# A change to a kernel

A Trainium2 kernel in Tile. Each change is traced through the code before it is run; then its result is given, and at the end why.

## The inputs

From the reference program:

~~~python
D_MODEL = 1024
BATCH = 1
SEQ = 256
DEPTH = 2
CTX_LEN = 256
GRID_W = 64
HEAD_DIM = D_MODEL // 16
N_FOURIER_GROUPS = 4
N_NA_HEADS = 4
N_GLA_HEADS = 4
N_GQA_HEADS = 4
N_GQA_KV_HEADS = 2
GQA_GROUP = N_GQA_HEADS // N_GQA_KV_HEADS
GLA_DK = HEAD_DIM // 2
GLA_DV = HEAD_DIM
GLA_GATE_RANK = 16
GLA_TAU = 16.0
GLA_CHUNK = 64
NA_ROWS = 8
NA_COLS = 16
Q_BLOCK = 128
D_FF = 256 * ((8 * D_MODEL // 3 + 255) // 256)
ROPE_THETA = 10000.0
EPS = 1e-6
N_MOD = 9
W_FOURIER = N_FOURIER_GROUPS * HEAD_DIM
W_NA = N_NA_HEADS * HEAD_DIM
W_GLA = N_GLA_HEADS * GLA_DV
W_GQA = N_GQA_HEADS * HEAD_DIM
D_MIX = W_FOURIER + W_NA + W_GLA + W_GQA
D_IN = sum(w for _, w in IN_LAYOUT)
MEM_LEN = 256
ROPE_THETA_2 = 500000.0
MLA_HEADS = 8
MLA_NOPE = 64
MLA_ROPE = 32
MLA_V = 64
MLA_Q_LORA = 384
MLA_KV_LORA = 256
DIFF_HEADS = 8
DIFF_D = 64
DIFF_ROT = DIFF_D // 4
MEM_HEADS = 4
MEM_HD = 128
N_BRANCH = 3
D_FF_2 = 4 * D_MODEL
DEEPNORM_ALPHA = (2 * DEPTH) ** 0.25
LN_EPS = 1e-5
def setup_inputs(seed=0):
    out = dict(first_inputs(seed))
    for name, value in second_inputs(seed + 1).items():
        if name != "x":
            out[name + "_2"] = value
    return out
def setup_inputs(seed=0):
    import zlib
    import numpy as np
    out = dict(_drawn_inputs(seed))
    spreads = {}
    factors = {'na_q_norm': 8.0,
     'na_k_norm': 8.0,
     'na_rpb': 8.0,
     'gla_w_gate_f': 3.041,
     'gla_b_gate_f': 8.0,
     'gla_w_gate_b': 3.152,
     'gla_b_gate_b': 8.0,
     'gla_norm': 3.786,
     'gqa_q_norm': 8.0,
     'gqa_k_norm': 8.0,
     'b_gate_2': 8.0,
     'mla_q_norm_2': 8.0,
     'mla_kv_norm_2': 8.0,
     'diff_subln_2': 8.0}
    for name, (base, spread) in spreads.items():
        noise = np.random.default_rng([zlib.crc32(name.encode()), seed]).standard_normal(out[name].shape)
        drawn = base * np.exp(spread * noise) if base else spread * noise
        out[name] = jnp.asarray(drawn.astype(out[name].dtype))
    for name, factor in factors.items():
        out[name] = (out[name] * factor).astype(out[name].dtype)
    return out
~~~

## The kernel

This version passes the check below. Parts that the changes do not touch are left out, as marked.

~~~python
import math
from contextlib import ExitStack
from itertools import islice
from types import SimpleNamespace
import numpy as np
import concourse.bacc as bacc
import concourse.bass as bass
import concourse.tile as tile
from concourse import mybir
from concourse.bass_utils import run_bass_kernel_spmd
F32 = mybir.dt.float32
F32R = mybir.dt.float32r
I32 = mybir.dt.int32
U8 = mybir.dt.uint8
AF = mybir.ActivationFunctionType
ALU = mybir.AluOpType
AX = mybir.AxisListType
PSUM = bass.MemoryType.PSUM
P = 128
D = 1024
KD = D // P
S = 256
DEPTH = 2
D_FF = 2816
NFF = D_FF // P
D_IN = 2336
N_IN = 7328
D_FF2 = 4096
NFF2 = D_FF2 // P
EPS = 1e-6
LN_EPS = 1e-5
ALPHA = (2 * DEPTH) ** 0.25
OFF = dict(fourier=0, na_q=256, na_k=512, na_v=768, gla_qk=1024, gla_v=1280, gla_r=1536,
           gates=1792, gqa_q=1824, gqa_kv=2080)
OFF2 = dict(c=0, dq=672, dk=1696, dv=2720, mq=3744, gates=4256)
LEVELS = [16, 8, 4, 2]
NMASK = len(LEVELS) + 1
ORDER = [('gla_in', 99), ('na_in', 99), ('na', 99), ('gla', 99), ('gqa_in', 99), ('gate', 99), ('gla_out', 99), ('gqa', 99), ('fourier', 99)]
MIX = (2, 3, 4, 5, 6, 7, 0, 1)
CST = {}
def _cst_layout():
    o = 0
    for name, w in (("ident", 128), ("oD", 128), ("eps", 2), ("hm", 4), ("inv", 4), ("b64", 128), ("one", 1)):
        CST[name] = (o, o + w)
        o += w
    return o
FILL = ((4, 1, ()), (4, 1, ()), (4, 1, ()), (4, 1, ()), (2, 2, ()), (1, 2, (0,)), (0, 1, (1,)), (1, 0, (2,)))
TAIL = 1
NCST = _cst_layout()
FST = {"bcs": (0, 256), "cl": (256, 768), "sl": (768, 1280)}
# ... lines 51 to 55 left out
def build(nc, tc, A, out, tap=None, upto=99):
    tap = tap or (lambda *a: None)
    with ExitStack() as ctx:
        _build(ctx, nc, tc, A, out, tap, upto)
def _build(ctx, nc, tc, A, out, tap, upto):
    act = nc.scalar.activation
    V = nc.vector
    newest = [None]
    def mm(*args, **kw):
        newest[0] = nc.tensor.matmul(*args, **kw)
        return newest[0]
    pool = lambda name, bufs=1, c=ctx, **k: c.enter_context(tc.tile_pool(name=name, bufs=bufs, **k))
    cp = pool("cp")
    wp = pool("wp", 1)
    pp = pool("pp", space=PSUM)
    BANKS = dict(mm=3, s=2, pt=1, po=1, pl=1)
    def PM(name, tag="mm"):
        return pp.tile([P, 512], F32, name=name, tag=tag, bufs=BANKS[tag])
    cst = cp.tile([P, NCST], F32, name="cst")
    first = CST["eps"][1]
    nc.sync.dma_start(out=cst[:, :first], in_=A["cst"][:, :first])
    C = {k: cst[:, a:b] for k, (a, b) in CST.items()}
    eps6, eps5 = C["eps"][:, 0:1], C["eps"][:, 1:2]
    vec2 = cp.tile([P, DEPTH, NV2], F32, name="vec2")
    fst = cp.tile([P, 1280], F32, name="fst")
    nlam = cp.tile([P, DEPTH], F32, name="nlam")
    x_all = cp.tile([P, KD, S], F32, name="x_all")
    xx = [x_all[:, d] for d in range(KD)]
    both = lambda t: t.unsqueeze(1).to_broadcast([P, 2, S])
    r2 = lambda t: t.rearrange("p (a b) -> p a b", b=256)
    r4 = lambda t: t.rearrange("p (a b) -> p a b", b=512)
    WB, HB = 4, 4
    loaded = []
    def raw_panel(srcs, n, new=lambda: wp.tile([P, 1024], F32, name="w", tag="w", bufs=WB)):
        out = []
        for src in srcs:
            kc = src.shape[0] // P
            k0, step = 0, kc
            while k0 < kc:
# ... lines 95 to 98 left out
                w = w[:, : (k1 - k0) * n].rearrange("p (k n) -> p k n", n=n)
                loaded.append(nc.sync.dma_start(out=w, in_=src[k0 * P:k1 * P].rearrange("(k p) n -> p k n", p=P)))
                out.append(w)
                k0 = k1
        return out
    def split(src, hi, lo):
        act(out=hi, in_=src, func=AF.Copy)
        V.tensor_tensor(out=lo, in0=src, in1=hi.bitcast(F32), op=ALU.subtract)
    def biased_split(src, b, hi, lo):
        act(out=hi, in_=src, func=AF.Identity, bias=b)
        V.scalar_tensor_tensor(out=lo, in0=src, scalar=b, in1=hi.bitcast(F32), op0=ALU.add, op1=ALU.subtract)
    WIDE, NARROW, MOVING = 8, 24, 36
    MOVING2 = (4, 12, 16, 20, 24, 28, 32, 40, 44, 48, 52, 56)
    LATE = 28
    def panel(*srcs, off=WIDE):
        n = srcs[0].shape[1]
        hs, ls = [], []
        for w in raw_panel(srcs, n):
            kc = w.shape[1]
            t = wp.tile([P, 2112], F32R, name="whl", tag="whl", bufs=HB)
            h, o = (t[:, a:a + kc * n].rearrange("p (k n) -> p k n", n=n) for a in (off, off + 1024))
            split(w, h, o)
            for k in range(kc):
                hs.append(h[:, k])
                ls.append(o[:, k])
        return hs, ls
    def panel_apart(tp, src):
        tags = iter(("P", "P", "PT", "PT", "P", "PT", "d2", "d2"))
        part = lambda name: tp.tile([P, 512], F32R, name=name, tag=(t := next(tags)), bufs=2 if t == "d2" else 3)
        hs, ls = [], []
        for w in raw_panel([src], 256):
            for i in (0, 2):
                h, o = r2(part("fh")), r2(part("fl"))
                split(w[:, i:i + 2], h, o)
                hs += [h[:, 0], h[:, 1]]
                ls += [o[:, 0], o[:, 1]]
        return hs, ls
    def mm3(ps, terms):
        n = len(terms)
        for i, (lh, ll, rh, rl) in enumerate(terms):
            mm(ps, lh, rh, start=i == 0, stop=False)
            mm(ps, lh, rl, start=False, stop=False)
            mm(ps, ll, rh, start=False, stop=i == n - 1)
    def lin_T(ps, pan, sel, H, c0, c1, step=512):
        ph, pl = pan
        for c in range(c0, c1, step):
            e = min(c1, c + step)
            mm3(ps[:, c - c0:e - c0], [(sel(ph[k]), sel(pl[k]), H[0][k][:, c:e], H[1][k][:, c:e])
                                       for k in range(len(H[0]))])
    def lin_tok(ps, pan, sel, H, t0):
        ph, pl = pan
        mm3(ps, [(H[0][k][:, t0:t0 + P], H[1][k][:, t0:t0 + P], sel(ph[k]), sel(pl[k]))
                 for k in range(len(H[0]))])
    def cols(a, b):
        return lambda x: x[:, a:b]
    order = mybir.DependencyInfo(mybir.DependencyClass.NoSync, mybir.DependencyReason.DATA)
    behind = lambda i, j: tc.add_manual_dep(i.ins, j.ins.name, order, reason="order")
    tables = {"others": [], "load": None}
    def other_table(ins):
        tables["others"].append(ins)
    def ln_exp_table():
        if tables["others"]:
            ld = nc.scalar.preload_act_table_set("natural_log_exp_and_others")
            for i in tables["others"][-4:]:
                tc.add_manual_dep(ld.ins, i.ins.name, order, reason="table set")
            tables["others"], tables["load"] = [], ld
    def ln(**kw):
        i = act(func=AF.Ln, **kw)
        if tables["load"] is not None:
            tc.add_manual_dep(i.ins, tables["load"].ins.name, order, reason="table set")
        return i
    def log_sigmoid(ps, n, m, tp, biases=(0.0,)):
        e = tp.tile([P, 512], F32, name="lse", tag="lse", bufs=2)[:, :n]
        w = n // len(biases)
        for i, b in enumerate(biases):
            o = slice(i * w, i * w + w)
            act(out=e[:, o], in_=ps[:, o], func=AF.Abs, bias=b)
            V.tensor_scalar(out=m[:, o], in0=ps[:, o], scalar1=b, scalar2=0.0, op0=ALU.add, op1=ALU.min)
        act(out=e, in_=e, func=AF.Exp, scale=-1.0)
        ln(out=e, in_=e, bias=1.0)
        V.tensor_tensor(out=m, in0=m, in1=e, op=ALU.subtract)
    def rs_tiles(tp):
        return [tp.tile([P, 512], F32, name=n, tag="rs", bufs=2) for n in ("rsy", "rst")]
    def rstd(p, tiles, eps=EPS):
        n = p.shape[-1]
        y, t = (i[:, :n] for i in tiles)
        ln(out=y, in_=p, bias=eps6 if eps == EPS else eps5)
        act(out=y, in_=y, func=AF.Exp, scale=-0.5)
        act(out=t, in_=y, func=AF.Square)
        V.scalar_tensor_tensor(out=t, in0=p, scalar=eps, in1=t, op0=ALU.add, op1=ALU.mult)
        V.scalar_tensor_tensor(out=t, in0=t, scalar=-3.0, in1=y, op0=ALU.add, op1=ALU.mult)
        return t
    flow = []
    def scores(parts, tp, bias=None, after=None):
# ... lines 193 to 205 left out
        nm = tp.tile([P, 2], F32, name="nm", tag="nm", bufs=6)[:, :m]
        sm = tp.tile([P, 2], F32, name="sm", tag="sm", bufs=6)[:, :m]
        V.tensor_reduce(out=nm, in_=s[:, :o].rearrange("p (m n) -> p m n", m=m), axis=AX.X, op=ALU.max, negate=True)
        p = tp.tile([P, 512], F32, name="p", tag="P", bufs=3)
# ... lines 210 to 212 left out
        V.reciprocal(out=sm, in_=sm)
        return p, sm, n
    def transposed(p, nb, tp, after=None):
        pt = PM("pt", "pt")
        for b in range(nb):
            newest[0] = nc.tensor.transpose(pt[:, b * P:(b + 1) * P], p[:, b * P:(b + 1) * P], C["ident"])
            if b == 0 and after:
                behind(newest[0], after)
        o = tp.tile([P, 512], F32, name="pts", tag="PT", bufs=3)
        act(out=o[:, : nb * P], in_=pt[:, : nb * P], func=AF.Copy)
        return o
    def weights(parts, tp, bias=None):
        p, r, n = scores(parts, tp, bias)
        for j in range(len(parts)):
            w = slice(j * n, j * n + n)
            V.tensor_scalar(out=p[:, w], in0=p[:, w], scalar1=r[:, j:j + 1], scalar2=None, op0=ALU.mult)
        return transposed(p, len(parts) * n // P, tp)
    def mem_keys(panels, M, t0, dst):
        for c, pn in enumerate(panels):
            ps = PM("pmk")
            for j in range(2):
                lin_T(ps[:, j * 256:j * 256 + 256], pn, cols(j * P, j * P + P), M, t0, t0 + 256)
            act(out=dst[:, c * 512:c * 512 + 512], in_=ps, func=AF.Copy)
    def mem_values(l, M, t0, dst):
        for c in range(2):
            pn = panel(A["mem_w_kv_2"][l][:, 512 + c * 256:768 + c * 256], off=MOVING2[2 * l + c])
            ps = PM("pmv")
            for tb in range(2):
                lin_tok(ps[:, tb * 256:tb * 256 + 256], pn, cols(0, 256), M, t0 + tb * P)
            act(out=r2(dst).rearrange("p (t c) n -> p t c n", c=2)[:, :, c], in_=r2(ps), func=AF.Copy)
    c1 = ExitStack()
    bp = c1.enter_context(tc.tile_pool(name="bp", bufs=1))
    z_all = cp.tile([P, KD, S], F32, name="z_all")
    zz = [z_all[:, d] for d in range(KD)]
    seqs = (x_all, z_all)
    axial = bp.tile([P, 512], F32, name="axial")
    vec1 = bp.tile([P, DEPTH, NV1], F32, name="vec1")
    nc.gpsimd.dma_start(out=vec1, in_=A["vec1"])
    bmod = bp.tile([P, DEPTH, 72], F32, name="bmod")
    nc.gpsimd.dma_start(out=bmod, in_=A["b_mod"])
    wg = bp.tile([P, DEPTH, 2, P], F32, name="wg")
    masks = bp.tile([P, NMASK, 32], U8, name="masks")
    cc = bp.tile([P, KD, 2], F32, name="cc")
# ... lines 256 to 259 left out
    mp = c1.enter_context(tc.tile_pool(name="mp", bufs=1))
    sc = mp.tile([P, 256], F32, name="sc", tag="SQ", bufs=1).rearrange("p (k n) -> p k n", n=32)
    V.memset(sc, 0.0)
    other_table(act(out=sc[:, :, 2:4], in_=cc, func=AF.Tanh, scale=0.5))
    V.scalar_tensor_tensor(out=cc, in0=sc[:, :, 2:4], scalar=1.0, in1=cc, op0=ALU.add, op1=ALU.mult)
    V.memset(sc[:, :, 2:4], 0.0)
    act(out=sc[:, :, 0:2], in_=cc, func=AF.Copy, scale=0.5)
    gv = bp.tile([P, DEPTH, NV1], F32, name="gv")
    V.tensor_scalar(out=gv, in0=vec1, scalar1=-0.5, scalar2=None, op0=ALU.mult)
    V.tensor_scalar(out=gv[:, :, 0:1], in0=gv[:, :, 0:1], scalar1=0.125, scalar2=None, op0=ALU.mult)
    V.tensor_scalar(out=gv[:, :, 2:3], in0=gv[:, :, 2:3], scalar1=0.125, scalar2=None, op0=ALU.mult)
    mods = [bp.tile([P, 72, 2], F32, name=f"mod{l}") for l in range(DEPTH)]
    def mod_panels(js, **kw):
        for j in js:
# ... lines 274 to 278 left out
            rows = mp.tile([P, 256], F32, name="mrow", tag="rpb", bufs=2)
# ... lines 280 to 282 left out
                nc.tensor.transpose(pt[:, b * P:(b + 1) * P], rows[:, b * P:(b + 1) * P], C["ident"])
# ... lines 284 to 291 left out
        V.tensor_tensor(out=m, in0=m, in1=bmod[:, l, a:b].unsqueeze(2).to_broadcast([P, b - a, 2]), op=ALU.add)
# ... lines 293 to 301 left out
    def mvec(l, i, d, s):
        return mods[l][:, 8 * i + d, s:s + 1]
    slab = lambda name, dt=F32: mp.tile([P, 512], dt, name=name, tag="slab", bufs=10)
    gslab = lambda name, dt=F32: mp.tile([P, 512], dt, name=name, tag="gslab", bufs=10)
    nslab = lambda name, dt=F32: mp.tile([P, 512], dt, name=name, tag="nslab", bufs=3)
    tmp = lambda name="t": mp.tile([P, 512], F32, name=name, tag="tmp", bufs=3)
    def mixing_constants(after):
        loads = []
        for t, n in ((cst[:, first:], A["cst"][:, first:]), (vec2, A["vec2"]), (wg, A["wg"]), (fst, A["fst"]),
                     (axial, A["axial"])):
            loads.append(nc.sync.dma_start(out=t, in_=n))
        mi = mp.tile([P, 512], I32, name="mi", tag="tmp", bufs=3)[:, : NMASK * 32].rearrange("p (m t) -> p m t", t=32)
        loads.append(nc.sync.dma_start(out=mi, in_=A["masks"]))
        V.tensor_copy(out=masks, in_=mi)
        for i in loads:
            behind(i, after)
    def gather(acc, sq, dp):
        if dp == 0:
            V.tensor_tensor(out=acc, in0=sq[:, :S], in1=sq[:, S:], op=ALU.add)
        elif dp < 3:
            for j in range(2):
                V.tensor_tensor(out=acc, in0=acc, in1=sq[:, j * S:j * S + S], op=ALU.add)
    def gathered(ps, acc, sq, dp):
        for i, src in enumerate([acc] if dp == 2 else [sq[:, :S], sq[:, S:]]):
            mm(ps[:, :S], C["oD"], src, start=dp == 2, stop=i == 1)
    class Norm:
        def __init__(self, l, ish, isc, ahead, late=False):
            self.args = l, ish, isc
            self.ahead, self.late = ahead, late
            self.ps, self.t, self.H, self.first = {}, None, ([], []), []
        def first_panel(self):
            self.first.append(panel_apart(mp, self.ahead[0]))
        def add(self, dp, *ss):
            for s in ss:
                if self.t is None:
                    self.t = rs_tiles(mp)
                sq = tmp("sq")
                acc = self.t[1][:, s * S:s * S + S]
                act(out=r2(sq), in_=seqs[s][:, 2 * dp:2 * dp + 2], func=AF.Square)
                gather(acc, sq, dp)
                if dp >= 2:
                    if dp == 2:
                        self.ps[s] = PM("pn", ("pl", "pt")[s])
                    gathered(self.ps[s], acc, sq, dp)
        def finish(self, s):
            if not self.first:
                self.first_panel()
            y = self.rstd(s)
            self.apply(s, y)
            if s == 0:
                self.first += [panel(w, off=WIDE if self.late else NARROW) for w in self.ahead[1:]]
        def rstd(self, s):
            if s == 0:
                ln_exp_table()
            return rstd(self.ps[s][:, :S], [i[:, s * S:s * S + S] for i in self.t])
        def place(self):
            if not self.H[0]:
                o = LATE if self.late else 0
                self.h, self.l = ([r4(mp.tile([P, 1088], F32R, name=n, tag=n, bufs=4)[:, o:o + 1024]) for _ in range(4)]
                                  for n in ("hh", "hl"))
                for i, ts in enumerate((self.h, self.l)):
                    self.H[i].extend(t[:, j] for t in ts for j in range(2))
# ... lines 364 to 381 left out
    def residual(l, i, d, ps, s):
        V.scalar_tensor_tensor(out=seqs[s][:, d], in0=ps, scalar=mvec(l, i, d, s), in1=seqs[s][:, d], op0=ALU.mult,
                               op1=ALU.add)
    def project(l, i, src, G, nseq, norm=None, side=None, order=None):
        held = []
# ... lines 387 to 421 left out
    def ffn(l, n, H, first, igate, nseq, norm, side=None, step=256):
        w1, w3, w2 = (A[f"ffn{n}_w{i}"][l] for i in (1, 3, 2))
        n = nseq * S
        G = ([], [])
        def hidden(c0, c1, step=512):
            for c in range(c0, c1, 2):
# ... lines 428 to 438 left out
                for j in range(2):
                    u = us[j]
                    th = tmp("th")
                    other_table(act(out=th[:, :n], in_=u[:, :n], func=AF.Tanh, scale=0.5))
                    V.scalar_tensor_tensor(out=th[:, :n], in0=th[:, :n], scalar=1.0, in1=u[:, :n], op0=ALU.add,
# ... lines 444 to 448 left out
                    gh, gl = (t[:, o:o + n] for t in (gslab("gh", F32R), slab("gl", F32R)))
                    split(th[:, :n], gh, gl)
                    G[0].append(gh)
                    G[1].append(gl)
# ... lines 453 to 458 left out
                    norm if g1 == NFF else None, side)
    def headnorm(raw, n, gain, dst, tiles=None, tag="po", apart=None):
        parts = [(slice(64 * j, 64 * j + 64), t) for j, t in enumerate(apart)] if apart else [(slice(0, P), dst)]
        if raw is not None:
            for r, d in parts:
                act(out=d[r], in_=raw[r], func=AF.Copy)
        sq, *tiles = tiles or [tmp("sqh"), *rs_tiles(mp)]
        sq = sq[:, :n]
        act(out=sq, in_=raw if apart else dst, func=AF.Square)
        def rest():
            pq = PM("phn", tag)
            after = newest[0]
            behind(mm(pq[:, :n], C["b64"], sq, start=True, stop=True), after)
            y = rstd(pq[:, :n], tiles)
            for r, d in parts:
                V.scalar_tensor_tensor(out=d[r], in0=d[r], scalar=gain[r], in1=y[r], op0=ALU.mult, op1=ALU.mult)
        return rest
    def heads_apart(*ts):
        for j, t in enumerate(ts):
            nc.gpsimd.memset(t[64 - 64 * j:128 - 64 * j], 0.0)
        return ts
    def mixing(l, H, first, last, side=None):
        W = A["w_in"][l]
        nT = 256 if last else 512
        zq = not last
        def wpan(name, n=256):
            if side:
                side()
            if name == "gla_qk":
                return first[0]
            wide = name in ("na_k", "gqa_kv") or not last
            return panel(W[:, OFF[name]:OFF[name] + n], off=MOVING if name in ("gla_v", "na_v") else WIDE if wide else NARROW)
        T = SimpleNamespace()
        MX = ([None] * KD, [None] * KD)
        def new_out(new, *ks):
            for k in ks:
                o = LATE if last else 0
                MX[0][k], MX[1][k] = (new(n, F32R)[:, o:o + nT] for n in ("mh", "ml"))
        def put(k, w, src):
            split(src, MX[0][k][:, w], MX[1][k][:, w])
        def gla_in():
            pan = wpan("gla_qk")
# ... lines 501 to 519 left out
            BC = []
# ... lines 521 to 528 left out
                        V.tensor_tensor_scan(out=a[:, o:o + 256], data0=C["one"].to_broadcast([P, 256]), data1=e[:, o:o + 256], initial=0.0,
                                             op0=ALU.mult, op1=ALU.add)
                    else:
                        V.tensor_tensor_scan(out=a[:, o:o + 256][:, ::-1], data0=C["one"].to_broadcast([P, 256]), data1=e[:, o:o + 256][:, ::-1],
                                             initial=0.0, op0=ALU.mult, op1=ALU.add)
# ... lines 534 to 546 left out
        def gla():
            gq, gk, bb, cc_ = T.gla
            gla_v = T.gla_v
            TAU = 1.0 / 16.0
            kz = mp.tile([P, 2, 256], F32, name="kz", tag="d2", bufs=2)
# ... lines 552 to 558 left out
                    nc.tensor.transpose(pt[:, (2 * dr + b) * P:(2 * dr + b + 1) * P], kz[:, dr, b * P:(b + 1) * P], C["ident"])
# ... lines 560 to 577 left out
            for s in range(nT // 256):
                o = 256 * s
                bs, cs, qs, ks = (t[:, o:o + 256] for t in (bb, cc_, gq, gk))
                qh = mp.tile([P, 4, 256], F32, name="qh", tag="qh", bufs=1)
                for h in range(4):
                    if h % 2 == 0:
                        V.tensor_scalar(out=qh[:, h], in0=qs, scalar1=C["hm"][:, h:h + 1], scalar2=None, op0=ALU.mult)
                    else:
                        act(out=qh[:, h], in_=qs, func=AF.Copy, scale=C["hm"][:, h:h + 1])
                def level(B):
                    hf = B // 2
                    nb = 256 // B
                    d = mp.tile([P, 2, 256], F32, name="dl", tag="d2", bufs=2)
# ... lines 591 to 601 left out
                    qm = mp.tile([P, 4, 256], F32, name="qm", tag="qm", bufs=1)
                    V.tensor_tensor(out=qm, in0=qh, in1=d[:, 0:1].to_broadcast([P, 4, 256]), op=ALU.mult)
                    return qm, d[:, 1]
                def products(qm, ke, n, other):
                    ps = PM("pl", "pl")
                    for kb in range(2):
                        for c in range(0, P, n):
                            o = c ^ n if other else c
                            mm(ps[c:c + n, 4 * n * kb:4 * n * kb + 4 * n].rearrange("p (h t) -> p h t", h=4), ke[:, kb * P + c:kb * P + c + n],
                               qm[:, :, kb * P + o:kb * P + o + n], start=True, stop=True)
                    return ps[:, : 8 * n].rearrange("p (b h t) -> p b h t", b=2, h=4)
                qm, ke = level(256)
                ST = []
# ... lines 615 to 622 left out
                SD = mp.tile([P, 2, 4, P], F32, name="SD", tag="SD", bufs=1)
# ... lines 624 to 628 left out
                SQ = mp.tile([P, 256], F32, name="SQ", tag="SQ", bufs=1)
                SQ = SQ.rearrange("p (b h t) -> p b h t", b=2, h=4)
                act(out=SQ, in_=products(*level(32), 32, False), func=AF.Copy)
                yield
                def put_masked(i, ps):
                    m = masks[:, i:i + 1, :].unsqueeze(1).to_broadcast([P, 2, 4, 32])
                    V.copy_predicated(out=SQ, mask=m, data=ps)
                for i, B in enumerate(LEVELS):
                    put_masked(i, products(*level(B), 32, False))
                    yield
                k2 = mp.tile([P, 2, 256], F32, name="k2", tag="d2", bufs=2)[:, 0]
                V.tensor_scalar(out=k2, in0=ks, scalar1=2.0, scalar2=None, op0=ALU.mult)
                put_masked(NMASK - 1, products(qh, k2, 32, False))
                for c in range(0, P, 32):
                    act(out=SD[c:c + 32, :, :, c:c + 32], in_=SQ[c:c + 32], func=AF.Copy)
                for j in range(2):
                    po = PM("pgo", "pl")
                    for qb in range(2):
                        dst = po[:, qb * P:(qb + 1) * P]
                        if s == 0:
                            for dr in range(2):
                                mm(dst, st[:, dr * 256 + j * P:dr * 256 + j * P + P],
                                   qx[:, dr * 256 + qb * P:dr * 256 + (qb + 1) * P], start=dr == 0, stop=False)
                        for kb in range(2):
                            for e in range(2):
                                h = 2 * j + e
                                mm(dst[64 * e:64 * e + 64], gla_v(2 * s + kb, 64 * h, 64 * h + 64),
                                   SD[:, kb, h, :] if kb == qb else ST[kb][:, h, :], start=s == 1 and kb == 0, stop=kb == 1)
                    if s == 0:
                        go.append(mp.tile([P, 512], F32, name="go", tag="go", bufs=2))
                    act(out=go[j][:, o:o + 256], in_=po[:, :256], func=AF.Copy)
                yield
            for j in range(2):
                tiles = [mp.tile([P, n], F32, name="gn", tag=t, bufs=b) for t, n, b in (("qm", 1024, 1), ("d2", 512, 2), ("d2", 512, 2))]
                headnorm(None, nT, gv[:, l, 4:5], go[j][:, :nT], tiles, "pl")()
            yield
        rests = []
        def later(f=None):
            for g in rests:
                g()
            rests[:] = [f] if f else []
# ... lines 670 to 697 left out
        def na():
            nq, nk, na_v = T.nq, T.nk, T.na_v
            new_out(slab, 2, 3)
            for hp in range(2):
                bts = []
                for j in range(2):
                    bt = mp.tile([P, 512], F32, name="rpb", tag="rpb", bufs=2)
# ... lines 705 to 735 left out
        def gqa_in():
            gqt = mp.tile([P, 3, 512], F32, name="gqt", tag="gqt", bufs=1)
# ... lines 738 to 758 left out
                nc.tensor.transpose(pt[:, b * P:(b + 1) * P], vt[:, b * P:(b + 1) * P], C["ident"])
# ... lines 760 to 798 left out
        def gate():
            pan = wpan("gla_r")
            T.sr = []
            for j in range(2):
                ps = PM("pgr")
                lin_T(ps[:, :nT], pan, cols(j * P, j * P + P), H, 0, nT)
                o = slab("sr")[:, :nT]
                log_sigmoid(ps[:, :nT], nT, o, mp)
                act(out=o, in_=o, func=AF.Exp)
                V.tensor_tensor(out=o, in0=o, in1=ps[:, :nT], op=ALU.mult)
                T.sr.append(o)
            yield
        def fourier():
            fb, fc, fs = fst[:, :256], fst[:, 256:768], fst[:, 768:]
            pan = wpan("fourier")
            U = []
# ... lines 815 to 820 left out
            FQ = []
# ... lines 822 to 838 left out
        def gla_out():
            new_out(gslab, 4, 5)
            for j in range(2):
                go = T.go[j][:, :nT]
                V.tensor_tensor(out=go, in0=go, in1=T.sr[j], op=ALU.mult)
                put(4 + j, slice(0, nT), go)
            yield
# ... lines 846 to 854 left out
    def tables2():
        tile = lambda dt, tag: mp.tile([P, 512], dt, name="tab", tag=tag, bufs=2)
        lt = r2(tile(F32, "rpb"))
        for l in range(DEPTH):
# ... lines 859 to 862 left out
            ls = cp.tile([P, 2], F32, name="ls", tag="ls", bufs=2)
# ... lines 864 to 867 left out
        posi = tile(I32, "rpb")
        nc.gpsimd.dma_start(out=posi[:, :256], in_=A["positions_2"].to_broadcast([P, 256]))
        posf, k = posi[:, 256:].bitcast(F32), posi[:, :256].bitcast(F32)
        V.tensor_copy(out=posf, in_=posi[:, :256])
        MAGIC = 12582912.0
        C1 = 6.28125
        C2 = float(np.float32(round((2 * math.pi - C1) * 2 ** 19) / 2 ** 19))
        C3 = float(np.float32(2 * math.pi - C1 - C2))
        PI = 3.1415925
        angles = []
        for t in range(2):
            both_ = r2(tile(F32, "lse"))
            for cs in range(2):
                a = both_[:, cs]
                V.tensor_scalar(out=a, in0=posf, scalar1=C["inv"][:, 2 * t + cs:2 * t + cs + 1], scalar2=None, op0=ALU.mult)
                V.tensor_scalar(out=k, in0=a, scalar1=1.0 / (2 * math.pi), scalar2=MAGIC, op0=ALU.mult, op1=ALU.add)
                V.tensor_scalar(out=k, in0=k, scalar1=MAGIC, scalar2=None, op0=ALU.subtract)
# ... lines 885 to 895 left out
    def _block2(c2):
        xp = c2.enter_context(tc.tile_pool(name="x2", bufs=1))
        xp.tile([P, 8], F32, name="pad")
        parts = xp.tile([P, 16 * S + 64], F32R, name="xhl")[:, LATE:LATE + 16 * S].rearrange("p (i d n) -> p i d n", i=2, n=S)
        mp = c2.enter_context(tc.tile_pool(name="b2", bufs=1))
        big = lambda name, dt=F32: r2(mp.tile([P, 2112], dt, name=name, tag="big", bufs=7)[:, LATE:LATE + 2048])
        med = lambda name, dt=F32: mp.tile([P, 1088], dt, name=name, tag="med", bufs=8)[:, LATE:LATE + 1024]
        tmp = lambda name="t": mp.tile([P, 512], F32, name=name, tag="tmp", bufs=5)
        x2 = lambda dp: x_all[:, 2 * dp:2 * dp + 2]
        mean = {n: mp.tile([P, P], F32, name=f"mean{n}") for n in (384, 256)}
        mean[128] = C["b64"]
        lks = [mp.tile([P, 2, 2, 256], F32R, name=f"lk{i}") for i in range(2)]
        for t in lks:
            for c in range(2):
                nc.gpsimd.memset(t[64 - 64 * c:128 - 64 * c, c].bitcast(F32), 0.0)
        for n, t in mean.items():
            V.memset(t, 1.0 / n)
        class Parts:
            def __init__(self):
                self.h, self.l = [], []
            def add(self, d, b=None):
                h, o = parts[:, 0, d], parts[:, 1, d]
                if b is None:
                    split(xx[d], h, o)
                else:
                    biased_split(xx[d], b, h, o)
                self.h.append(h)
                self.l.append(o)
            def __getitem__(self, i):
                return (self.h, self.l)[i]
        X = Parts()
# ... lines 927 to 930 left out
        def vec(l, name, k):
            a = VEC2[name][0] + k
            return vec2[:, l, a:a + 1]
# ... lines 934 to 937 left out
        def memory():
            mh, ml = big("memh", F32R), big("meml", F32R)
            for i, r in enumerate(raw_panel([A["memT"]], 256)):
                split(r, mh[:, 4 * i:4 * i + 4], ml[:, 4 * i:4 * i + 4])
            return [mh[:, k] for k in range(KD)], [ml[:, k] for k in range(KD)]
        def rope(q, rot, ct, st_, rows, nh):
            b = lambda t: t[rows].unsqueeze(1).to_broadcast([rows.stop - rows.start, nh, 256])
            V.tensor_tensor(out=rot, in0=rot, in1=b(st_), op=ALU.mult)
            V.tensor_tensor(out=q, in0=q, in1=b(ct), op=ALU.mult)
            V.tensor_tensor(out=q, in0=q, in1=rot, op=ALU.add)
        def rms2(raws, mat, l, name, hi, lo):
            n = len(raws)
            pq = PM("prm", "pl")
            for k, r in enumerate(raws):
                sq = tmp("sq2")[:, :256]
                act(out=sq, in_=r, func=AF.Square)
                mm(pq[:, :256], mean[mat], sq, start=k == 0, stop=k == n - 1)
            y = rstd(pq[:, :256], rs_tiles(mp))
            for k, r in enumerate(raws):
                t = tmp("rm2")[:, :256]
                V.scalar_tensor_tensor(out=t, in0=r, scalar=vec(l, name, k), in1=y, op0=ALU.mult, op1=ALU.mult)
                split(t, hi[:, k], lo[:, k])
        class LayerNorm:
            def __init__(self, factor):
                self.d, self.v, self.factor = PM("pld", "pl"), PM("plv", "po"), factor
                self.t = rs_tiles(mp)
# ... lines 964 to 981 left out
            def finish(self, l, g, b, final):
# ... lines 983 to 987 left out
                X = None if final else Parts()
# ... lines 989 to 1006 left out
        for l in range(DEPTH):
            W = A["w_in_2"][l]
            pan = lambda o, n=256: panel(W[:, o:o + n])
            def lin2(pn, name, tag="mm"):
                ps = PM(name, tag)
                for j in range(2):
                    lin_T(ps[:, j * 256:j * 256 + 256], pn, cols(j * P, j * P + P), X, 0, 256)
                return ps
# ... lines 1015 to 1026 left out
            CQ = ([cqh[:, k] for k in range(3)], [cql[:, k] for k in range(3)])
            CK = ([ckh[:, k] for k in range(2)], [ckl[:, k] for k in range(2)])
# ... lines 1029 to 1042 left out
            R = slice(64, 96)
# ... lines 1044 to 1107 left out
            def prepare(hp):
# ... lines 1109 to 1111 left out
                lq = r2(mp.tile([P, 512], F32R, name="lq", tag="tmp", bufs=5))
# ... lines 1113 to 1123 left out
            G = [None] * 3
            def gate(br, c):
                if c == 0:
                    G[br] = big("gate")
                pn, ps = pan(OFF2["gates"] + 1024 * br + 256 * c), PM("pga")
                for j in range(2):
                    lin_T(ps[:, 256 * j:256 * j + 256], pn, cols(j * P, j * P + P), X, 0, 256)
                    yield
                for j in range(2):
                    other_table(act(out=G[br][:, 2 * c + j], in_=ps[:, 256 * j:256 * j + 256], func=AF.Tanh, scale=-0.5,
                                    bias=vec(l, "bg", 8 * br + 2 * c + j)))
            wb = A["w_branch_2"][l]
            OM = ([moh[:, k] for k in range(4)], [mol[:, k] for k in range(4)])
            OE = ([eh[:, k] for k in range(4)], [el[:, k] for k in range(4)])
# ... lines 1138 to 1150 left out
            D = []
            def subln(hp):
                if not D:
                    ln_exp_table()
                    D.extend((big("dh", F32R), big("dl", F32R)))
                w = slice(2 * hp, 2 * hp + 2)
                y = rstd(dk[:, w].rearrange("p a b -> p (a b)"), rs_tiles(mp), eps=LN_EPS)
                t = tmp("dn")
                V.scalar_tensor_tensor(out=r2(t), in0=dq[:, w], scalar=vec(l, "sub", 0), in1=r2(y), op0=ALU.mult, op1=ALU.mult)
                split(r2(t), D[0][:, w], D[1][:, w])
            def others():
                for br in (0, 2, 1):
                    for c in range(4):
                        yield from gate(br, c)
                for dp in range(4):
                    yield from merge(dp)
            todo = others()
            ready = {0: prepare(0)}
            def attend(u, after=None):
                hp, qb = divmod(u, 2)
                if qb == 0 and hp < 3:
                    ready[hp + 1] = prepare(hp + 1)
                a, b_, lk = ready[hp]
                w = slice(qb * P, qb * P + P)
                (p0, r0, _), (p1, r1, _) = (
                    scores([((a[:, c, j, w], b_[:, c, j]), (a[:, c, j, w], lk[:, c, j]))
                            for j in range(2)], mp, after=after) for c in range(2))
                for j in range(2):
                    u, v_ = p0[:, 256 * j:256 * j + 256], p1[:, 256 * j:256 * j + 256]
                    V.tensor_scalar(out=v_, in0=v_, scalar1=r1[:, j:j + 1], scalar2=nlam[:, l:l + 1], op0=ALU.mult,
                                    op1=ALU.mult)
                    V.scalar_tensor_tensor(out=u, in0=u, scalar=r0[:, j:j + 1], in1=v_, op0=ALU.mult, op1=ALU.add)
                return p0
            squares = []
            def mean_square(hp, after):
                pq = PM("pds", "pl")
                behind(mm(pq, mean[128], squares.pop(), start=True, stop=True), after)
                act(out=dk[:, 2 * hp:2 * hp + 2], in_=r2(pq), func=AF.Copy)
            p = attend(0)
            for u, (n0, n1, sub) in enumerate(FILL):
                hp, qb = divmod(u, 2)
                for _ in islice(todo, n0):
                    pass
# ... lines 1194 to 1198 left out
                for _ in islice(todo, n1):
                    pass
                after = newest[0]
                w = slice(qb * P, qb * P + P)
                po = PM("pdo", "po")[:, :256]
                for j in range(2):
                    h = 2 * hp + j
                    for b in range(2):
                        ins = mm(po[:, j * P:j * P + P], dv[:, b, P * h:P * h + P], pt[:, (2 * j + b) * P:(2 * j + b + 1) * P],
                                 start=b == 0, stop=b == 1)
                        if j == b == 0:
                            behind(ins, after)
                act(out=dq[:, 2 * hp:2 * hp + 2, w], in_=po.rearrange("p (j q) -> p j q", j=2), func=AF.Copy)
                if qb:
                    squares.append(tmp("sqd"))
                    act(out=r2(squares[0]), in_=dq[:, 2 * hp:2 * hp + 2], func=AF.Square)
                if u == 7:
                    for _ in islice(todo, TAIL):
                        pass
                    mean_square(3, newest[0])
                for i in sub:
                    subln(i)
# ... lines 1221 to 1224 left out
            OD = ([D[0][:, k] for k in range(8)], [D[1][:, k] for k in range(8)])
            gmh, gml = big("mgh", F32R), big("mgl", F32R)
            for dp in range(4):
# ... lines 1228 to 1232 left out
                w = slice(2 * dp, 2 * dp + 2)
                m = r2(tmp("m"))
                V.scalar_tensor_tensor(out=m, in0=G[1][:, w], scalar=1.0, in1=r2(ps), op0=ALU.subtract, op1=ALU.mult)
                V.tensor_tensor(out=m, in0=m, in1=G[0][:, w], op=ALU.add)
                act(out=gmh[:, w], in_=m, func=AF.Copy, scale=-0.5)
                V.scalar_tensor_tensor(out=gml[:, w], in0=m, scalar=-0.5, in1=gmh[:, w].bitcast(F32), op0=ALU.mult, op1=ALU.subtract)
            norm = LayerNorm(ALPHA)
            MG = ([gmh[:, k] for k in range(8)], [gml[:, k] for k in range(8)])
            for dp in range(4):
                if l == 0 and dp == 3:
                    M = memory()
# ... lines 1244 to 1252 left out
            X = norm.finish(l, "g1", "b1", False)
# ... lines 1254 to 1256 left out
            def hidden(g, c0, c1):
                if g not in hid:
                    hid[g] = (big("gh2", F32R), big("gl2", F32R))
                gh, gl = hid[g]
                for c in range(c0, c1):
                    o = g * 1024 + c * 256
                    ps = lin2(panel(A["mlp_w1_2"][l][:, o:o + 256]), "pm1")
                    t = tmp("rl")
                    act(out=t, in_=ps, func=AF.Relu)
                    V.tensor_tensor(out=t, in0=t, in1=ps, op=ALU.mult)
                    split(r2(t), gh[:, 2 * c:2 * c + 2], gl[:, 2 * c:2 * c + 2])
# ... lines 1268 to 1272 left out
            for g in range(4):
# ... lines 1274 to 1277 left out
                GG = ([gh[:, k] for k in range(8)], [gl[:, k] for k in range(8)])
# ... lines 1279 to 1288 left out
            X = norm.finish(l, "g2", "b2", l == DEPTH - 1)
# ... lines 1290 to 1297 left out
    crow = dram.tile([2, D], F32, name="crow")
    def dots(first=False):
        tile = lambda tag, w=1024: mp.tile([P, w], F32, name="dot", tag=tag, bufs=1)[:, :1024]
        c2, count = [], []
        def step(l, f):
# ... lines 1303 to 1312 left out
            w = tile("gqt", 1536) if len(count) % 3 == 0 else wp.tile([P, 1024], F32, name="w", tag="w", bufs=WB)
# ... lines 1314 to 1320 left out
    def stepper(todo, each, skip):
        calls = []
        def side(n=1):
            calls.append(None)
            for _ in range(each if len(calls) > skip else 0):
                if todo:
                    todo.pop(0)()
        return side
    def ffn_ahead(l, n):
        return [A[f"ffn{n}_w{i}"][l][:, :2 * P] for i in (1, 3)]
# ... lines 1331 to 1341 left out
    for l in range(DEPTH):
# ... lines 1343 to 1360 left out
        MX = mixing(l, norm.H, norm.first, last)
# ... lines 1362 to 1367 left out
        def side2():
            if todo and todo.pop(0):
                for i, r in enumerate(raw_panel([A["memT"]], 256)):
                    for j in range(2):
                        split(r[:, 2 * j:2 * j + 2], norm.h[2 * i + j][:, :, S:], norm.l[2 * i + j][:, :, S:])
# ... lines 1373 to 1378 left out
        if last:
            mem_keys(now.first, now.H, S, mk[0])
            now.first = [panel(w) for w in ffn_ahead(l, 2)]
            later = [lambda: None, lambda: None, tables2]
            side = lambda n=1: later and later.pop(0)()
        else:
            step = dots()
# ... lines 1386 to 1400 left out
    for d in range(0, KD, 2):
        nc.sync.dma_start(out=out[d * P:(d + 2) * P].rearrange("(k p) n -> p k n", p=P), in_=x_all[:, d:d + 2])
def _consts():
    c = np.zeros((P, NCST), np.float32)
    def put(name, v):
        a, b = CST[name]
        c[:, a:b] = v
    p = np.arange(P)
    put("ident", np.eye(P))
    put("oD", 1.0 / D)
    put("b64", (p[:, None] // 64 == p[None] // 64) / 64.0)
    put("hm", (p[:, None] // 32 == np.arange(4)[None]).astype(np.float32))
    put("one", 1.0)
    put("eps", np.array([EPS, LN_EPS], np.float32))
    inv = np.zeros((P, 4), np.float32)
    im = np.float32(500000.0) ** (-np.arange(0, 32, 2, dtype=np.float32) / np.float32(32))
    idf = np.float32(500000.0) ** (-np.arange(0, 16, 2, dtype=np.float32) / np.float32(16))
    for r in range(32):
        inv[64 + r, 0] = im[r % 16]
        inv[64 + r, 1] = im[r % 16] * (-1 if r < 16 else 1)
    for h in (0, 64):
        for r in range(16):
            inv[h + r, 2] = idf[r % 8]
            inv[h + r, 3] = idf[r % 8] * (-1 if r < 8 else 1)
    put("inv", inv)
    k = np.arange(64)
    a64 = 2 * np.pi * np.outer(k, k) / 64
    b64 = (p[:, None] // 64 == p[None] // 64)
    f = np.zeros((P, 1280))
    f[:, 0:128] = np.tile(np.cos(a64), (2, 2)) * b64
    f[:, 128:256] = np.tile(np.sin(a64), (2, 2)) * b64
    t = np.arange(256)
    aL = 2 * np.pi * (np.outer(t, t) % 256) / 256
    f[:, 256:768] = (np.cos(aL) / 128).reshape(2, P, 256).transpose(1, 0, 2).reshape(P, 512)
    f[:, 768:1280] = (-np.sin(aL) / 128).reshape(2, P, 256).transpose(1, 0, 2).reshape(P, 512)
    row, col = (t // 64).astype(np.float32), (t % 64).astype(np.float32)
    fr = np.float32(10000.0) ** (-np.arange(16, dtype=np.float32) / np.float32(16))
    ang = np.concatenate([row[:, None] * fr, col[:, None] * fr], -1).astype(np.float32).T.astype(np.float64)
    ax = np.zeros((P, 512))
    for h in range(2):
        ax[64 * h:64 * h + 32, :256] = np.cos(ang)
        ax[64 * h + 32:64 * h + 64, :256] = np.cos(ang)
        ax[64 * h:64 * h + 32, 256:] = -np.sin(ang)
        ax[64 * h + 32:64 * h + 64, 256:] = np.sin(ang)
    m = np.zeros((P, NMASK, 32), np.int32)
    p, q = p[:, None] % 32, np.arange(32)[None]
    for i, B in enumerate(LEVELS):
        m[:, i] = p // B == q // B
    m[:, NMASK - 1] = p == q
    return c, f.astype(np.float32), ax.astype(np.float32), m
def _rpb_layout(rpb):
    r, c = np.arange(256) // 64, np.arange(256) % 64
    cs = np.clip(c - 8, 0, 48)
    inside = (c[None] >= cs[:, None]) & (c[None] < cs[:, None] + 16)
    ri = r[None] - r[:, None] + 7
    ci = np.clip(c[None] - c[:, None] + 15, 0, 30)
    b = np.where(inside, rpb[:, :, ri, ci], np.float32(-1e30))
    return np.ascontiguousarray(b.reshape(DEPTH, 4, 2, P, 256).transpose(0, 1, 3, 2, 4))
def arrays(i):
# ... lines 1460 to 1473 left out
    two = lambda n: np.tile(f(n), (1, 2))
# ... lines 1475 to 1477 left out
    a["vec2"] = np.concatenate([ch(n) for n in ("mla_q_norm_2", "mla_kv_norm_2", "diff_subln_2", "b_gate_2", "ln1_g_2",
                                                "ln1_b_2", "ln2_g_2", "ln2_b_2")], -1)
    z = np.zeros((DEPTH, 16, P), np.float32)
    a["wg"] = np.stack([np.concatenate([f("gla_w_gate_f"), z], 1), np.concatenate([z, f("gla_w_gate_b")], 1)],
                       1).transpose(2, 0, 1, 3)
    a["wg"] = np.concatenate([a["wg"]] * 4, 0)
    g = OFF["gqa_q"]
    a["w_gq"] = f("w_in")[:, :, g:g + 256].reshape(DEPTH, D, 2, 2, 64).swapaxes(2, 3).reshape(DEPTH, D, 256)
    a["rpb"] = _rpb_layout(f("na_rpb"))
    a["cst"], a["fst"], a["axial"], a["masks"] = _consts()
    return {k: np.ascontiguousarray(v) for k, v in a.items()}
def kernel(**inputs):
    nc = bacc.Bacc("TRN2", target_bir_lowering=False, num_devices=1, dynamic_dma_scratch_size=8192)
    a = arrays(inputs)
    A = {k: nc.dram_tensor("in_" + k, v.shape, mybir.dt.from_np(v.dtype), kind="ExternalInput").ap() for k, v in a.items()}
    out = nc.dram_tensor("out_xT", (D, S), F32, kind="ExternalOutput").ap()
    with tile.TileContext(nc) as tc:
        build(nc, tc, A, out)
    r = run_bass_kernel_spmd(nc, [{"in_" + k: v for k, v in a.items()}], core_ids=[0])
    return np.ascontiguousarray(r.results[0]["out_xT"].T)[None]
~~~

## The check

Each version is built for the chip and then run in the instruction-level simulator with its race detector on. The run must end, and the outputs must be finite and agree with the reference within bounds. A version can fail by a data race, a semaphore race, a deadlock, NaN or inf, wrong values, a read of memory that it has not written, or a refusal by the build. The simulator fills memory that was never written with NaN and refuses most reads of bytes that still belong to an earlier tile. Tile gives a tile its slot at its first write; tiles of one tag take their slots in the order in which the code first writes them, while other ready work may be reordered; a deadlock over slots is found when the kernel is built.

## Change 1, to the kernel above

~~~diff
--- before.py
+++ after.py
@@ -40,7 +40,7 @@
 CST = {}
 def _cst_layout():
     o = 0
-    for name, w in (("ident", 128), ("oD", 128), ("eps", 2), ("hm", 4), ("inv", 4), ("b64", 128), ("one", 1)):
+    for name, w in (("ident", 128), ("oD", 128), ("eps", 2), ("hm", 4), ("inv", 4), ("one", 1)):
         CST[name] = (o, o + w)
         o += w
     return o
@@ -76,6 +76,7 @@
     nc.sync.dma_start(out=cst[:, :first], in_=A["cst"][:, :first])
     C = {k: cst[:, a:b] for k, (a, b) in CST.items()}
     eps6, eps5 = C["eps"][:, 0:1], C["eps"][:, 1:2]
+    ones = cp.tile([P, P], F32R, name="ones")
     vec2 = cp.tile([P, DEPTH, NV2], F32, name="vec2")
     fst = cp.tile([P, 1280], F32, name="fst")
     nlam = cp.tile([P, DEPTH], F32, name="nlam")
@@ -313,6 +314,9 @@
         mi = mp.tile([P, 512], I32, name="mi", tag="tmp", bufs=3)[:, : NMASK * 32].rearrange("p (m t) -> p m t", t=32)
         loads.append(nc.sync.dma_start(out=mi, in_=A["masks"]))
         V.tensor_copy(out=masks, in_=mi)
+        mo = tmp("mo")[:, :P]
+        loads.append(nc.sync.dma_start(out=mo, in_=A["b64"]))
+        act(out=ones, in_=mo, func=AF.Copy)
         for i in loads:
             behind(i, after)
     def gather(acc, sq, dp):
@@ -462,13 +466,15 @@
         if raw is not None:
             for r, d in parts:
                 act(out=d[r], in_=raw[r], func=AF.Copy)
-        sq, *tiles = tiles or [tmp("sqh"), *rs_tiles(mp)]
-        sq = sq[:, :n]
+        hi, lo, *tiles = tiles or [mp.tile([P, 512], F32R, name=m, tag="tmp", bufs=3) for m in ("sqh", "sql")] + rs_tiles(mp)
+        sq, hi, lo = tiles[1][:, :n], hi[:, :n], lo[:, :n]
         act(out=sq, in_=raw if apart else dst, func=AF.Square)
+        split(sq, hi, lo)
         def rest():
             pq = PM("phn", tag)
             after = newest[0]
-            behind(mm(pq[:, :n], C["b64"], sq, start=True, stop=True), after)
+            behind(mm(pq[:, :n], ones, hi, start=True, stop=False), after)
+            mm(pq[:, :n], ones, lo, start=False, stop=True)
             y = rstd(pq[:, :n], tiles)
             for r, d in parts:
                 V.scalar_tensor_tensor(out=d[r], in0=d[r], scalar=gain[r], in1=y[r], op0=ALU.mult, op1=ALU.mult)
@@ -659,7 +665,8 @@
                     act(out=go[j][:, o:o + 256], in_=po[:, :256], func=AF.Copy)
                 yield
             for j in range(2):
-                tiles = [mp.tile([P, n], F32, name="gn", tag=t, bufs=b) for t, n, b in (("qm", 1024, 1), ("d2", 512, 2), ("d2", 512, 2))]
+                parts = r4(mp.tile([P, 1024], F32R, name="gn", tag="qm", bufs=1))
+                tiles = [parts[:, 0], parts[:, 1]] + [mp.tile([P, 512], F32, name="gn", tag="d2", bufs=2) for _ in range(2)]
                 headnorm(None, nT, gv[:, l, 4:5], go[j][:, :nT], tiles, "pl")()
             yield
         rests = []
@@ -903,13 +910,15 @@
         tmp = lambda name="t": mp.tile([P, 512], F32, name=name, tag="tmp", bufs=5)
         x2 = lambda dp: x_all[:, 2 * dp:2 * dp + 2]
         mean = {n: mp.tile([P, P], F32, name=f"mean{n}") for n in (384, 256)}
-        mean[128] = C["b64"]
         lks = [mp.tile([P, 2, 2, 256], F32R, name=f"lk{i}") for i in range(2)]
         for t in lks:
             for c in range(2):
                 nc.gpsimd.memset(t[64 - 64 * c:128 - 64 * c, c].bitcast(F32), 0.0)
         for n, t in mean.items():
             V.memset(t, 1.0 / n)
+        m128 = tmp("m128")[:, :P]
+        V.memset(m128, 1.0 / P)
+        act(out=ones, in_=m128, func=AF.Copy)
         class Parts:
             def __init__(self):
                 self.h, self.l = [], []
@@ -1184,7 +1193,9 @@
             squares = []
             def mean_square(hp, after):
                 pq = PM("pds", "pl")
-                behind(mm(pq, mean[128], squares.pop(), start=True, stop=True), after)
+                hi, lo = squares.pop()
+                behind(mm(pq, ones, hi, start=True, stop=False), after)
+                mm(pq, ones, lo, start=False, stop=True)
                 act(out=dk[:, 2 * hp:2 * hp + 2], in_=r2(pq), func=AF.Copy)
             p = attend(0)
             for u, (n0, n1, sub) in enumerate(FILL):
@@ -1210,8 +1221,10 @@
                             behind(ins, after)
                 act(out=dq[:, 2 * hp:2 * hp + 2, w], in_=po.rearrange("p (j q) -> p j q", j=2), func=AF.Copy)
                 if qb:
-                    squares.append(tmp("sqd"))
-                    act(out=r2(squares[0]), in_=dq[:, 2 * hp:2 * hp + 2], func=AF.Square)
+                    sq = tmp("sqd")
+                    act(out=r2(sq), in_=dq[:, 2 * hp:2 * hp + 2], func=AF.Square)
+                    squares.append([mp.tile([P, 512], F32R, name=n, tag="tmp", bufs=5) for n in ("sqe", "sqf")])
+                    split(sq, *squares[0])
                 if u == 7:
                     for _ in islice(todo, TAIL):
                         pass
@@ -1408,7 +1421,6 @@
     p = np.arange(P)
     put("ident", np.eye(P))
     put("oD", 1.0 / D)
-    put("b64", (p[:, None] // 64 == p[None] // 64) / 64.0)
     put("hm", (p[:, None] // 32 == np.arange(4)[None]).astype(np.float32))
     put("one", 1.0)
     put("eps", np.array([EPS, LN_EPS], np.float32))
@@ -1485,6 +1497,8 @@
     a["w_gq"] = f("w_in")[:, :, g:g + 256].reshape(DEPTH, D, 2, 2, 64).swapaxes(2, 3).reshape(DEPTH, D, 256)
     a["rpb"] = _rpb_layout(f("na_rpb"))
     a["cst"], a["fst"], a["axial"], a["masks"] = _consts()
+    p = np.arange(P)
+    a["b64"] = ((p[:, None] // 64 == p[None] // 64) / 64.0).astype(np.float32)
     return {k: np.ascontiguousarray(v) for k, v in a.items()}
 def kernel(**inputs):
     nc = bacc.Bacc("TRN2", target_bir_lowering=False, num_devices=1, dynamic_dma_scratch_size=8192)
~~~

### Trace

1. The hunks in order.
- `_cst_layout`: `b64` leaves `cst`; `one` moves from column 394 to 266; `NCST` goes from 395 to 267.
- `ones`: new F32R tile [128,128] in `cp`.
- `mixing_constants`: `mo` (tag `tmp`, bufs=3) is loaded from `A["b64"]` and copied to `ones` on ScalarE.
- `headnorm`: two F32R `tmp` tiles `hi`, `lo`; `sq` now lives in `tiles[1]`; two matmuls into `pq`.
- `gla`: the `qm` slot holds `hi`, `lo` as halves of a [128,1024] F32R tile; two `d2` tiles.
- `_block2`: alias `mean[128]` removed; `ones` rewritten with 1/128 through `m128` (tag `tmp`, bufs=5).
- `mean_square`: two matmuls into `pq` (tag `pl`).
- FILL loop: `sq`, `sqe`, `sqf`, three `tmp` tiles.
- `_consts` and `arrays`: `b64` becomes its own input.

2. Layout. `first = CST["eps"][1]` stays 258. `hm` (258..262) and `inv` (262..266) stay in place. `C` and `put` both index through `CST`, so `C["one"]` follows to column 266 on both sides. The printed uses of `C["b64"]` were `headnorm` and `mean[128]`; both are replaced.

3. The removed alias. Did the old `V.memset(t, 1.0 / n)` loop overwrite `C["b64"]` with 1/128 for block 2? It did, since `mean[128]` was in the dict. The new code does the same job: `V.memset(m128, 1.0 / P)` then `act(out=ones, in_=m128, func=AF.Copy)`. 1/128 and 1/64 are powers of two, so the copy to F32R loses nothing. The write follows the block-1 reads of `ones` in program order on a tracked tile, which gives the write-after-read edge. `rms2` reads `mean[mat]`; its callers are left out, and the printed shapes (3 chunks for CQ, 2 for CK) match keys 384 and 256.

4. First write of `ones`. It is `act(out=ones, in_=mo, ...)` inside `mixing_constants`, the function that also loaded `cst[:, first:]`, where `b64` sat at columns 266..394. So `ones` is written at the same point of program order at which the old matrix arrived. The call site is left out. The DMA is F32 to F32 on `nc.sync`, no cast. `behind(i, after)` orders only the loads behind `after`. `mi` and `mo` each hold a `tmp` slot until one copy reads it; those copies need no further `tmp` slot, since `ones` is an untagged `cp` tile.

5. Aliasing of `sq` with `tiles[1]`. In `rstd`, `y, t = (i[:, :n] for i in tiles)`, so `t` is the tile that holds `sq`. The order is Square into `t`, `split(sq, hi, lo)` reading it on ScalarE and VectorE, then `act(out=t, in_=y, func=AF.Square)` in `rest()`. By then `sq` has no remaining reader: the matmuls read `hi` and `lo`. After the star-unpack `tiles` has two entries in both call forms, default (2 + 2) and `gla` (2 + 2).

6. Accumulation in `pq`. The first matmul has `start=True`, the second adds onto the same columns. The Trainium skill, PSUM — Partial Sum Buffer, states that the first flag clears the bits of the bank, and a later matmul adds where they are set. `pq` is [128,512] F32, one whole bank, with no second group in it. The sum is `ones.T @ (hi + lo)`, with no third term needed because `ones` has no low part. Both operands are F32R, written by ScalarE or VectorE with F32R outputs, in SBUF, starting at partition 0; the widths are at most 512 columns.

7. Slots of tag `rs` (bufs=2) in `headnorm`. Before, both `rs` tiles were first written in `rest()`. Now `rst` is first written at the `headnorm` call and `rsy` in `rest()`. `later(f)` runs the previous rest and then stores `f`; if a caller writes `later(headnorm(...))`, call k+1 is traced before rest k. First-write order is then rst1, rst2, rsy1, rsy2. Two slots go to rst1 and rst2. rsy1 needs a slot; rst1 is released only after rest 1, which needs rsy1. rst2 is released only after rest 2, which needs rsy2, which comes behind rsy1. That is a cycle. The same order on `tmp` (bufs=3) gives hi1, lo1, hi2, lo2: lo2 waits for hi1, released by the first matmul of rest 1, which needs only a `po` bank; that part resolves.

8. Does that order occur? The callers in `na_in` and `gqa_in` are left out. The printed `later` is:
`for g in rests: g()` then `rests[:] = [f] if f else []`.
Two uses fit it. With `later(headnorm(...))`, Python evaluates the argument first and step 7 holds. With `later()` ahead of the `headnorm` call, the order is rst1, rsy1, rst2, rsy2 and each pair frees before the next. The signature `f=None` and the storing of `f` after running the old entry fit the first form better: one call both flushes and stores. A separate `later()` before each `headnorm` is not shown by any printed line. `log_sigmoid` uses `lse`, not `rs`, so `gate` adds nothing here. The printed lines show the cycle only under the first form.

9. `gla` call. `headnorm(None, ...)()` runs `rest` at once. For j=0: `tiles[1]` (d2 slot), `parts` (qm slot, 4096 bytes as before), then `y` (second d2 slot). For j=1 the d2 slots free after the final multiply of j=0, and `qm` after its second matmul. `r4` gives [128,2,512], and `nT` is 512 or 256. No cycle forms.

10. Block-2 `tmp` (bufs=5). At u=1,3,5,7 three tiles are written; `sq` frees after `split`, while `sqe`, `sqf` live until `mean_square`. `squares` holds one entry, popped at each call, so `squares[0]` is the new pair. At u=1: live `lq` tiles from `prepare`, plus two held squares, one more than before. `subln` at u=5,6,7 takes `dn` briefly. Between the squares and `mean_square` lie `islice(todo, n0)` steps; `merge` and `prepare` are partly left out. A temporary there waits only for short-lived tiles unless five long-lived ones are held, which the printed lines do not show.

11. Space. `cst` shrinks by 512 bytes per partition and `ones` adds 512. Tags keep their sizes: `tmp` 2048 bytes, `qm` 4096. No PSUM tile is added.

12. Weighing. Values, PSUM flags, space and the rewrite of `ones` close on printed lines. One fault stays open: the `rs` order of step 7, which would be a slot deadlock found at build, ahead of any run. It needs two deferred `headnorm` calls to overlap, which no printed line shows; the diff itself moves `sq` into `tiles[1]` because three `tmp` slots cannot hold `sq`, `hi`, `lo` beside other work, an arrangement that works when each rest is flushed before the next call. The verdict resting on printed lines is a pass. The riskiest new access is the Square into `tiles[1]`, overwritten in `rstd` only after `split(sq, hi, lo)` has read it. Should the version fail, the forecast is the deadlock over `rs`.

Verdict before the run: it passes the check (chance of passing: 62 in 100).

### Result

The version deadlocked.

~~~text
DeadlockException: Deadlock detected!
Tile gkz_4357 (needed by I-4359, InstMemset from kernel.py::484) is waiting for a slot of tag 'nslab' of pool 'mp' (bufs=3); all of that tag's slots are held by gkz_4356, nk_3421, nk_3468.
Tile rpb_3710 (needed by I-3711, InstDMACopy from kernel.py::712) is waiting for a slot of tag 'rpb' (without tag= or offset=, a tile's tag is its name) of pool 'mp' (bufs=2); all of that tag's slots are held by rpb_3616, rpb_3618.
Tile rsy_3337 (needed by I-3379, InstActivation from kernel.py::167) is waiting for a slot of tag 'rs' of pool 'mp' (bufs=2); all of that tag's slots are held by rst_3338, rst_3372.
Tile phn_3433 (needed by I-3434, InstMatmult from kernel.py::65) is waiting for a slot of tag 'po' of pool 'pp' (bufs=1); all of that tag's slots are held by phn_3376.
Tile dot_5771 (needed by I-5772, InstDMACopy from kernel.py::1327) is waiting for a slot of tag 'gqt' of pool 'mp' (bufs=1); all of that tag's slots are held by gqt_4355.
Tile pgr_4570 (needed by I-4571, InstMatmult from kernel.py::65) is waiting for a slot of tag 'mm' of pool 'pp' (bufs=3); all of that tag's slots are held by pnk_3395, pnk_3442, pqv_4508.
Tile whl_5042 (needed by I-5043, InstActivation from kernel.py::106) is waiting for a slot of tag 'whl' (without tag= or offset=, a tile's tag is its name) of pool 'wp' (bufs=4); all of that tag's slots are held by whl_4564, whl_4567, whl_4932, whl_4935.
Tile w_5174 (needed by I-5175, InstDMACopy from kernel.py::101) is waiting for a slot of tag 'w' (without tag= or offset=, a tile's tag is its name) of pool 'wp' (bufs=4); all of that tag's slots are held by w_5038, w_5040, w_5102, w_5104.
If the tiles on a line above must be live at the same time, raise bufs= for their tag or give some of them another tag.
  line 1508, in kernel: with tile.TileContext(nc) as tc:
~~~

## Trying a fix

Step 7's first form is confirmed: rsy_3337 waits while rst_3338 and rst_3372 hold tag 'rs'; phn_3433 waits behind phn_3376. The fault is `sq` in `tiles[1]` before `rest`. A repair can leave every default 'rs' write inside `rest`, including the parts, without adding 'tmp' pressure.

~~~diff
--- before.py
+++ after.py
@@ -467,14 +467,15 @@
             for r, d in parts:
                 act(out=d[r], in_=raw[r], func=AF.Copy)
-        hi, lo, *tiles = tiles or [mp.tile([P, 512], F32R, name=m, tag="tmp", bufs=3) for m in ("sqh", "sql")] + rs_tiles(mp)
-        sq, hi, lo = tiles[1][:, :n], hi[:, :n], lo[:, :n]
+        sq = (tiles[3] if tiles else tmp("sq"))[:, :n]
         act(out=sq, in_=raw if apart else dst, func=AF.Square)
-        split(sq, hi, lo)
         def rest():
+            hi, lo, *yt = tiles or [mp.tile([P, 512], F32R, name=m, tag="rs", bufs=2) for m in ("sqh", "sql")] + rs_tiles(mp)
+            hi, lo = hi[:, :n], lo[:, :n]
+            split(sq, hi, lo)
             pq = PM("phn", tag)
             after = newest[0]
             behind(mm(pq[:, :n], ones, hi, start=True, stop=False), after)
             mm(pq[:, :n], ones, lo, start=False, stop=True)
-            y = rstd(pq[:, :n], tiles)
+            y = rstd(pq[:, :n], yt)
             for r, d in parts:
                 V.scalar_tensor_tensor(out=d[r], in0=d[r], scalar=gain[r], in1=y[r], op0=ALU.mult, op1=ALU.mult)
~~~

A pending call now holds one 'tmp' tile and no 'rs' tile. Inside `rest` the 'rs' order is sqh, sql, rsy, rst; the two matmuls release the first pair for the second, so two slots suffice. Sizes and slot counts stay equal. The gla call still passes four tiles and runs `rest` at once. The risk is a second deadlock that the first hid, most likely over block 2's 'tmp', where sqe and sqf stay held across partly left-out code. Chance of passing: 77 in 100.

The patched version passed the check.

The run confirms that with every default `rs` write inside `rest`, the deadlock is gone and no second fault was hidden behind it. The patch cures the fault and keeps the two-matmul form. It gives up an early `split`, which now belongs to `rest`, and in the default form `rsy` and `rst` wait for the matmuls to release the parts. Block 2's `tmp` order held as it stood. Keeping every default `rs` write inside `rest` is one repair, not the only one: the message also names a larger `bufs=` or another tag. The patched version was not run on a chip.

## Why change 1 failed

The rule is Tile's: a tile gets its slot at its first write, and tiles of one tag are first written in code order. Before the change, `sq` was `tmp("sqh")` and both `rs` tiles were first written in `rest()`, so a pending call held no `rs` slot and each pair could be released before the next one was needed.

On a chip. The build stops while the instructions are being ordered, so no program exists and nothing reaches a chip.

The trace in hindsight. Step 7 derived the cycle exactly: "rst1, rst2, rsy1, rsy2". Step 8 conceded that `f=None` and the storing of `f` "fit the first form better". Step 12 then set this aside with "an arrangement that works when each rest is flushed before the next call", an inference from the apparent intent of the diff, not from code.

The printed `later` runs the old entry and then stores `f`. An argument built in the call itself is evaluated first, and so is its Square into `rst`. `headnorm` returning `rest` unrun points the same way. The calls in `na_in` and `gqa_in` are left out, so the overlap itself is read from the message: rst_3372 holds its slot while rsy_3337 still waits for one. The weight belonged on the deadlock.

Step 5 cleared the aliasing of `sq` as a data hazard only. Step 7's remark on `tmp` agrees with the message, where the first `rest` got its `po` bank and `tmp` is not among the waiting tags. Step 10 found no cycle in block 2, and the patched version passed with those lines unchanged.

To carry over. When a change moves the first write of a pooled tile from a deferred closure into the call that creates it, list the first writes of that tag across two overlapping calls against `bufs`. If the printed helper allows the overlap and the list forms a cycle, the apparent intent of the diff does not close it.
